# A change to a kernel

A Trainium2 kernel in raw Bass. Each change is traced through the code before it is run; then its result is given, and at the end why.

## The inputs

From the reference program:

~~~python
D_MODEL = 1024
BATCH = 1
SEQ = 1024
DEPTH = 1
DEC_BATCH = 8
DEC_SEQ = 8
PAST_LEN = 8192
PAGE_SIZE = 128
HEAD_DIM = 64
N_HEADS_A = D_MODEL // 128
WIDTH_A = N_HEADS_A * HEAD_DIM
WIDTH_B = D_MODEL - WIDTH_A
MIX_WIDTH = WIDTH_A + WIDTH_B
DILATED_BRANCHES = ((128, 1), (512, 4), (2048, 16))
WIN_MAX = 2048
CONV_WIDTH = 31
D_FF = 2816
N_MEM = 256
N_HEADS_X = 4
HEAD_DIM_X = D_MODEL // N_HEADS_X
EPS = 1e-6
kernel_name = 'hybrid_dilated_conformer_decoder_step'
_drawn_inputs = setup_inputs
def setup_inputs(seed: int = 0) -> dict:
    key = jax.random.key(seed)
    ks = iter(jax.random.split(key, 48))
    nrm = lambda shape, scale: jax.random.normal(next(ks), shape, jnp.float32) * scale
    gain = lambda shape: 1.0 + nrm(shape, 0.02)
    w_buf = min(WIN_MAX, PAST_LEN)
    L = DEPTH
    return {
        'x_prompt': nrm((BATCH, SEQ, D_MODEL), 1.0),
        'x_sample': nrm((DEC_BATCH, DEC_SEQ, D_MODEL), 1.0),
        'mem_prompt': nrm((BATCH, N_MEM, D_MODEL), 1.0),
        'cache_win_k': nrm((L, DEC_BATCH, w_buf, N_HEADS_A, HEAD_DIM), 1.0),
        'cache_win_v': nrm((L, DEC_BATCH, w_buf, N_HEADS_A, HEAD_DIM), 1.0),
        'cache_conv': nrm((L, DEC_BATCH, CONV_WIDTH - 1, WIDTH_B), 0.5),
        'cache_mem_k': nrm((L, DEC_BATCH, N_MEM, N_HEADS_X, HEAD_DIM_X), 1.0),
        'cache_mem_v': nrm((L, DEC_BATCH, N_MEM, N_HEADS_X, HEAD_DIM_X), 1.0),
        'ffn1_norm': gain((L, D_MODEL)),
        'ffn1_gate': nrm((L, D_MODEL, D_FF), D_MODEL ** -0.5),
        'ffn1_up': nrm((L, D_MODEL, D_FF), D_MODEL ** -0.5),
        'ffn1_down': nrm((L, D_FF, D_MODEL), D_FF ** -0.5),
        'mix_norm': gain((L, D_MODEL)),
        'w_in': nrm((L, D_MODEL, 3 * WIDTH_A + 2 * WIDTH_B), D_MODEL ** -0.5),
        'conv_w': nrm((L, CONV_WIDTH, WIDTH_B), CONV_WIDTH ** -0.5),
        'conv_b': nrm((L, WIDTH_B), 0.02),
        'conv_ln_g': gain((L, WIDTH_B)),
        'conv_ln_b': nrm((L, WIDTH_B), 0.02),
        'w_out': nrm((L, MIX_WIDTH, D_MODEL), MIX_WIDTH ** -0.5),
        'xattn_norm': gain((L, D_MODEL)),
        'mem_norm': gain((L, D_MODEL)),
        'w_cq': nrm((L, D_MODEL, N_HEADS_X * HEAD_DIM_X), D_MODEL ** -0.5),
        'w_ck': nrm((L, D_MODEL, N_HEADS_X * HEAD_DIM_X), D_MODEL ** -0.5),
        'w_cv': nrm((L, D_MODEL, N_HEADS_X * HEAD_DIM_X), D_MODEL ** -0.5),
        'w_co': nrm((L, N_HEADS_X * HEAD_DIM_X, D_MODEL), (N_HEADS_X * HEAD_DIM_X) ** -0.5),
        'ffn2_norm': gain((L, D_MODEL)),
        'ffn2_gate': nrm((L, D_MODEL, D_FF), D_MODEL ** -0.5),
        'ffn2_up': nrm((L, D_MODEL, D_FF), D_MODEL ** -0.5),
        'ffn2_down': nrm((L, D_FF, D_MODEL), D_FF ** -0.5),
        'final_norm': gain((D_MODEL,)),
    }
def setup_inputs(seed=0):
    import zlib
    import numpy as np
    out = dict(_drawn_inputs(seed))
    spreads = {}
    factors = {'ffn1_norm': 6.81,
     'mix_norm': 2.694,
     'conv_b': 3.682,
     'conv_ln_g': 50.52,
     'conv_ln_b': 59.304,
     'xattn_norm': 23.089,
     'mem_norm': 8.644,
     'ffn2_norm': 26.368,
     'final_norm': 25.104,
     'cache_win_k': 2.756,
     'cache_win_v': 3.339}
    for name, (base, spread) in spreads.items():
        noise = np.random.default_rng([zlib.crc32(name.encode()), seed]).standard_normal(out[name].shape)
        drawn = base * np.exp(spread * noise) if base else spread * noise
        out[name] = __import__('jax').numpy.asarray(drawn.astype(out[name].dtype))
    for name, factor in factors.items():
        out[name] = (out[name] * factor).astype(out[name].dtype)
    return out
~~~

## The kernel

This version passes the check below. Parts that the changes do not touch are left out, as marked.

~~~python
from collections import defaultdict
from contextlib import ExitStack
import concourse.bass as bass
import numpy as np
from concourse import mybir
F32 = mybir.dt.float32
F32R = mybir.dt.float32r
ALU = mybir.AluOpType
ACT = mybir.ActivationFunctionType
AX = mybir.AxisListType
P = 128
D = 1024
KT = D // P
SEQ, NB, TS = 1024, 8, 8
TSAMP = NB * TS
T = SEQ + TSAMP
CHUNKS = [(0, 384), (384, 384), (768, T - 768)]
NC = len(CHUNKS)
# ... lines 19 to 22 left out
CT = WA // P
CONVW = 31
PAD = CONVW - 1
NMEM, HX, HDX = 256, 4, 256
# ... lines 27 to 33 left out
QT = SEQ // P
MT = NMEM // P
# ... lines 36 to 73 left out
def decoder_layer(nc, I, O):
    ctx = ExitStack()
    def sem(name):
        return ctx.enter_context(nc.semaphore(name))
    def alloc(stack, name, shape, dt=F32):
        return stack.enter_context(nc.sbuf_tensor(name, shape, dt))
    z = nc.dram_tensor("z_scratch", (20 * P, T), F32).ap()
    zx = nc.dram_tensor("zx_scratch", (KT * P, T), F32).ap()
    mix = nc.dram_tensor("mix_scratch", (KT * P, T), F32).ap()
    mixx = nc.dram_tensor("mixx_scratch", (KT * P, T), F32).ap()
# ... lines 84 to 88 left out
    ident = alloc(ctx, "ident", [P, P])
# ... lines 90 to 97 left out
    with ExitStack() as g:
# ... lines 99 to 131 left out
        with ExitStack() as f:
            stage = alloc(f, "stage", [P, 4, T])
            xq = [alloc(f, "xq0", [P, 2, SEQ])]
            xk = alloc(f, "xk", [P, 2, 2, NMEM])
            xv = alloc(f, "xv", [P, 2, 2, HDX])
        with ExitStack() as f:
            mixin = alloc(f, "mixin", [P, NC, KT, 384])
        with ExitStack() as f:
            U = alloc(f, "U", [P, CT, T])
# ... lines 141 to 160 left out
    with ExitStack() as g:
# ... lines 162 to 169 left out
        kc = alloc(g, "kc", [P, 2, SEQ])
        vc = alloc(g, "vc", [P, 2, SEQ])
# ... lines 172 to 175 left out
        oT = alloc(g, "oT", [P, 2, SEQ])
        stat = alloc(g, "stat", [P, 4, 3, 2])
        O2 = alloc(g, "O2", [P, 2, 2, HD])
    with ExitStack() as g:
        Kw.append(alloc(g, "Kw1", [P, OB + RB, WA]))
# ... lines 181 to 187 left out
        halves = alloc(g, "halves", [P, H * TS])
        sstat = alloc(g, "sstat", [P, 8])
        mix0 = alloc(g, "mix0", [P, MIX0])
        Vw = alloc(g, "Vw", [P, 2, OB + RB, WA])
        oS = alloc(g, "oS", [P, CT, NB, TS])
# ... lines 193 to 212 stand in the diff
    w_hi = sem("w_hi")
    w_split = sem("w_split")
    unit_done = sem("unit_done")
    row_done = sem("row_done")
    met = sem("met")
    phase_end = sem("phase_end")
    OUT = O
# ... lines 220 to 231 left out
    class Sems:
        def __init__(self, tag, shared=None, base=None):
            self.tag, self.made, self.base = tag, {} if shared is None else shared, defaultdict(int, base or {})
# ... lines 235 to 238 left out
    S = {n: Sems(n) for n in ("st", "mk", "conv", "pa", "sa", "xa", "xs")}
# ... lines 240 to 256 left out
        S[n] = Sems("g", shared, base)
# ... lines 258 to 274 left out
    mem_c = {n: I[f"cache_mem_{n}"].rearrange("o b (p j) h e -> (o b) p j (h e)", j=2) for n in "kv"}
# ... lines 276 to 354 left out
    def arrive(eng):
        eng.drain().then_inc(phase_end, 1)
    def barrier(eng, n):
        eng.drain().then_inc(phase_end, 1)
        eng.wait_ge(phase_end, 3 * n)
    @block.sync
    def _(sp):
        def load_unit(parity, split_needed, src, dst=None):
            sp.wait_ge(w_split, split_needed)
            sp.dma_start(raw[:, parity] if dst is None else dst, src).then_inc(raw_full[parity], 16)
        def ffn_loads(name):
            u0 = UNIT[name]
            gate, up, down = W[f"{name}_gate"], W[f"{name}_up"], DOWN[f"{name}_down"]
            with sp.Fori(0, FG) as i:
                for j in range(6):
                    if j < 4:
                        src = (gate, up)[j % 2][:, :, bass.ds(i * (2 * P) + (j // 2) * P, P)]
                        dst = None
                    else:
                        src = down[bass.ds(i * (2 * P) + (j - 4) * P, P), :]
                        dst = raw[:, j % 2].rearrange("p k n -> p (k n)")
                    load_unit(j % 2, i * 6 + (u0 + j + 1), src, dst)
# ... lines 377 to 379 left out
        def col_loads(name, first=0):
            u0, n = UNIT[name] + first, dict(plan)[name] - first
            with sp.Fori(0, n // 4) as i:
                for j in range(4):
                    load_unit(j % 2, i * 4 + (u0 + j + 1), W[name][:, :, bass.ds(i * (4 * P) + (first + j) * P, P)])
        def in_loads():
            u0 = UNIT["w_in"]
            with sp.Fori(0, CT // 2) as i:
                for j in range(4):
                    load_unit(j % 2, i * 4 + (u0 + j + 1),
                              W["w_in"][:, :, bass.ds(i * (2 * P) + (3 * CT + j // 2 + CT * (j % 2)) * P, P)])
# ... lines 391 to 398 stand in the diff
                             .rearrange("(k p) t -> p k t", p=P)).then_inc(s[name], 16)
        L = S["load"]
        def load_tile(m):
            n, t = tile_rows(m), m - MT
            src = mem_tok[m * P:m * P + n, :] if m < MT else x_tok[t * P:t * P + n, :] if t < QT else xs_tok
            sp.dma_start(tokens_of(m), src).then_inc(L[f"in{group_of(m)}"], 16)
# ... lines 405 to 408 left out
        sp.dma_start(mem_gain[:], I["mem_norm"].to_broadcast([P, D])).then_inc(S["mk"]["gain"], 16)
# ... lines 410 to 417 left out
        for name, c0, n in rows:
# ... lines 419 to 435 left out
        with sp.Fori(0, H // 4) as i:
            for p in range(2):
                sp.wait_ge(A["s_full"], i * WN + WP * (p + 1))
                for dst, r0 in ((vT, 2 * CT), (kTp, CT), (qT, 0)):
                    sp.dma_start(dst[:, p], z[bass.ds(i * (2 * P) + (r0 + p) * P, P), 0:SEQ]).then_inc(A[f"in{p}"], 16)
# ... lines 441 to 447 left out
        for dst, r0 in ((Qall, 0), (Kall, CT)):
            sp.dma_start(dst[:], z[r0 * P:(r0 + CT) * P, SEQ:T].rearrange("(k p) t -> p k t", p=P)
                         ).then_inc(B["qk_in"], 16)
        def load_rows(dst, n, b, done):
            c = win_c[n][bass.ds(b, 1), :, :].rearrange("b w e -> (b w) e")
            old = c[0:OLD, :].rearrange("(n g s r) e -> n g s (r e)", g=32, s=8, r=2)
            for n_ in range(OB // 2):
                sp.dma_start(dst[:, 2 * n_:2 * n_ + 2, :], old[n_, :, 0:4]).then_inc(done, 16)
            sp.dma_start(dst[:, OB:OB + RB, :], c[OLD:WBUF, :].rearrange("(p r) e -> p r e", r=RB)).then_inc(done, 16)
        def load_keys(b, slot):
            load_rows(Kw[slot], "k", b, B[f"k{slot}"])
        def load_values(b, slot, row):
            sp.wait_ge(B["v_used"], b + 1)
            load_rows(Vw[:, slot], "v", b, B[f"v{slot}"])
            sp.dma_start(Vn[:, slot], win_s["v"][bass.ds(row, TS), :]).then_inc(B[f"v{slot}"], 16)
        load_keys(0, 0)
        sp.wait_ge(phase_end, 3 * 5)
        with sp.Fori(0, NB // 2 - 1) as i:
            for q in range(2):
                sp.wait_ge(B["s_full"], i * 2 + (q + 2))
                load_keys(i * 2 + (q + 1), (q + 1) % 2)
                load_values(i * 2 + q, q, i * (2 * TS) + q * TS)
        sp.wait_ge(B["s_full"], NB)
        load_keys(NB - 1, 1)
# ... lines 472 to 486 stand in the diff
            sp.dma_start(xq[h % 2][:], zx[h * HDX:(h + 1) * HDX, 0:SEQ].rearrange("(k p) t -> p k t", p=P)
                         ).then_inc(X[f"in{h % 2}"], 16)
        def load_memory(h):
            sp.dma_start(xk[:, h % 2], mkT[h * HDX:(h + 1) * HDX, :].rearrange("(k p) t -> p k t", p=P)
                         ).then_inc(X[f"in{h % 2}"], 16)
            sp.dma_start(xv[:, h % 2], mem_o["v"][:, :, h * HDX:(h + 1) * HDX]).then_inc(X[f"in{h % 2}"], 16)
        sp.wait_ge(M["h"], M.base["h"] + NC * KT)
        for h in range(2):
            load_memory(h)
        col_loads("w_cq")
        for n in QUEUES[:2]:
            sp.wait_ge(NX[n], NX.base[n] + 32)
        load_queries(0)
        sp.wait_ge(phase_end, 3 * 8)
# ... lines 501 to 526 stand in the diff
        ffn_loads("ffn2")
        F = S["fin"]
        yp = OUT["y_prompt"].rearrange("b t d -> (b t) d")
        for t in range(QT + 1):
            n = P if t < QT else TSAMP
            sp.wait_ge(F["tok"], F.base["tok"] + 2 * (t + 1))
            dst = yp[t * P:t * P + n, :] if t < QT else OUT["y_sample"].rearrange("b t d -> (b t) d")
            sp.dma_start(dst, ytok[0:n, t, :]).then_inc(F["out0"], 16)
        sp.wait_ge(F["out0"], F.base["out0"] + 16 * (QT + 1))
    @block.gpsimd
    def _(pool):
        pool.memset(ident[:], 0.0).then_inc(setup_done, 1)
# ... lines 539 to 541 left out
        pool.affine_select(out=ident[:], in_=ident[:], compare_op=ALU.not_equal, fill=1.0, base=0,
                           pattern=[[-1, P]], channel_multiplier=1).then_inc(setup_done, 1)
        pool.sem_inc(w_split, 2)
        def split(parity, full, m, hi, lo, slot_sem, slot_need, hi_here=True):
            pool.wait_ge(raw_full[parity], full)
            pool.wait_ge(slot_sem, slot_need)
            pool.sem_inc(met, 1)
# ... lines 549 to 552 left out
        def ffn_split(name, phase):
            u0, c0, r0 = UNIT[name], COL[name], ROW[name]
            with pool.Fori(0, FG) as i:
                for j in range(6):
# ... lines 557 to 559 left out
                    else:
                        pool.wait_ge(phase_end, 3 * phase)
# ... lines 562 to 569 left out
        def sort_classes():
            A = S["pa"]
            with pool.Fori(0, H // 4) as i:
                for p in range(2):
                    pool.wait_ge(A[f"in{p}"], i * 64 + 64)
                    pool.sem_inc(met, 1)
                    pool.tensor_copy(qs[:, p].rearrange("c (t r j) -> c t r j", r=DIL, j=FAR),
                                     qT[:, p].rearrange("c (t j r) -> c t r j", r=DIL, j=FAR)).then_inc(A["sorted"], 1)
                    for src, dst in ((kTp, kc), (vT, vc)):
                        if p == 0 and dst is kc:
                            pool.wait_ge(phase_end, 3 * 4)
                        if p == 0 and dst is vc:
                            pool.wait_ge(S["conv"]["obst"], 16 * NC)
                            pool.sem_inc(met, 1)
                        pool.tensor_copy(dst[:, p].rearrange("c (r s) -> c r s", r=DIL),
                                         src[:, p].rearrange("c (s r) -> c r s", r=DIL)).then_inc(A["sorted"], 1)
# ... lines 586 to 593 left out
    def _(pe):
        pe.sem_inc(unit_done, SLOTS)
        pe.sem_inc(row_done, 2)
        pe.sem_inc(S["pa"]["s_full"], WN)
# ... lines 598 to 715 left out
        L, Z, C, M = S["load"], S["st"], S["conv"], S["mk"]
# ... lines 717 to 753 left out
        def kv_tokens(j):
            src = (kvT, vvT)[j]
# ... lines 756 to 847 left out
        with pe.Fori(0, H // 4) as i:
# ... lines 849 to 907 left out
            def turn_output(n):
                pe.wait_ge(A["scaled"], i * WN + (n + 1))
                pe.sem_inc(met, 1)
                pe.transpose(ps[:, 6 + n % 2, P:2 * P], O2[:, n % 2].rearrange("p h e -> p (h e)"), ident[:]
                             ).then_inc(A["o_full"], 1)
# ... lines 913 to 933 left out
        barrier(pe, 5)
        B = S["sa"]
        pe.sem_inc(B["s_full"], 2)
        pe.sem_inc(B["v_used"], 2)
        pe.wait_ge(B["qz"], 2)
        with pe.Fori(0, NB // SQ) as i:
            def bank_of(j):
                pe.wait_ge(B[("t_freea", "t_freed")[j % 2]], i * (SJ // 2) + (j // 2 + 1))
                return j % 2
            def evacuated(j):
                pe.wait_ge(B[("t_freea", "t_freed")[j % 2]], i * (SJ // 2) + (j // 2 + 2))
            def key_group(q, g):
# ... lines 946 to 951 left out
                mm.then_inc(B["t_full"], 1)
            def scores(q, k):
# ... lines 954 to 971 left out
                if last:
                    mm.then_inc(B["s_full"], 1)
            def probabilities(q, part):
# ... lines 975 to 978 left out
                pe.sem_inc(met, 1)
# ... lines 980 to 983 left out
                mm.then_inc(B["t_full"], 1)
# ... lines 985 to 994 left out
            def turn_output(q):
                pe.wait_ge(B["ov"], i * SQ + (q + 1))
                pe.wait_ge(B["o_free"], i * (2 * SQ) + (2 * q + 1))
                pe.sem_inc(met, 1)
# ... lines 999 to 1026 left out
        X, NX = S["xa"], S["nx"]
        pe.sem_inc(X["o_full"], XN)
        with pe.Fori(0, HX // 2) as i:
            def xscores(n):
# ... lines 1031 to 1037 left out
                mm.then_inc(X["s_full"], 1)
            def xturn(n):
                pe.wait_ge(X["p"], i * XN + (n + 1))
                pe.wait_ge(X["t_free"], i * XN + (n + 1))
                for k in range(2):
                    mm = pe.transpose(ps[:, 2 + n % 2, k * P:(k + 1) * P], Xb[:, n % 3, k * P:(k + 1) * P], ident[:])
                mm.then_inc(X["t_full"], 1)
            def xvalues(n):
# ... lines 1046 to 1048 left out
                for d in range(2):
                    for k in range(2):
                        mm = pe.matmul(ps[:, 4 + n % 2, d * P:(d + 1) * P], xv[:, p, k, d * P:(d + 1) * P],
                                       XT[:, n % 2, k, :], start=(k == 0), stop=(k == 1))
                mm.then_inc(X["o_full"], 1)
# ... lines 1054 to 1058 left out
                if n + 2 < XN:
                    xscores(n + 2)
                xturn(n)
                if n >= 1:
                    xvalues(n - 1)
# ... lines 1064 to 1115 stand in the diff
        def turn_out(t):
            n, c = P if t < QT else TSAMP, min(t // 3, NC - 1)
            pe.wait_ge(N2["res"], N2.base["res"] + NC * KT * (FG - 1) + 4 + KT * (c + 1))
            if t in (2, 3, 4, 5, 8):
                pe.wait_ge(F["tok"], F.base["tok"] + 2 * ((t if t < 6 else 6) - 1))
            for h in range(2):
                for k in range(4):
                    mm = pe.transpose(ps[0:n, y_bank(t) + h, k * P:(k + 1) * P], x[:, 4 * h + k, t * P:t * P + n],
                                      ident[:])
# ... lines 1125 to 1132 left out
    def _(act):
        def norm(s, chunks, src, sqt, rst, tbt, hit, split=True):
            for what, c, m in norm_order(len(chunks)):
                c0, n = chunks[c]
                if what == "sq":
# ... lines 1138 to 1140 left out
                    act.activation(sqt[:, j % 4, 0:n], src[:, m, c0:c0 + n], ACT.Square).then_inc(s["sq"], 1)
# ... lines 1142 to 1144 left out
                elif what == "tile" and split:
                    j = c * KT + m
                    act.wait_ge(s["t"], s.base["t"] + j + 1)
                    act.copy(hit[:, m, c0:c0 + n], tbt[:, j % 3, 0:n]).then_inc(s["hi"], 1)
        def ffn(name, s):
            c0_ = COL[name]
            def groups(i):
# ... lines 1152 to 1160 left out
                def hi(j):
# ... lines 1162 to 1164 left out
                    act.copy(hidh[:, f, c0:c0 + n], ht[:, j % 2, 0:n]).then_inc(s["hhi"], 1)
# ... lines 1166 to 1173 left out
        def store_proj(name, s, stg, nunits, first, dst):
            with act.Fori(0, nunits // 4) as i:
                for w in range(4):
                    act.wait_ge(s[f"st{w % 2}"], s.base[f"st{w % 2}"] + i * 32 + 16 * (w // 2 + 1))
                    for c, (c0, n) in enumerate(CHUNKS):
# ... lines 1179 to 1183 left out
                        act.copy(stg[:, w % 2, c0:c0 + n], ps[:, j % 4, 0:n]).then_inc(s["free"], 1)
# ... lines 1185 to 1189 left out
        def gate_units(s):
            C = S["conv"]
# ... lines 1192 to 1210 left out
        def tap_samples(k):
            C = S["conv"]
# ... lines 1213 to 1223 left out
        def ln_squares():
            C, N = S["conv"], S["ln"]
# ... lines 1226 to 1229 left out
        def ln_roots():
            C, N = S["conv"], S["ln"]
# ... lines 1232 to 1234 left out
        def ln_end():
            C = S["conv"]
            for c, (c0, n) in enumerate(CHUNKS):
# ... lines 1238 to 1242 left out
                act.dma_start(mix[CT * P:KT * P, c0:c0 + n].rearrange("(k p) t -> p k t", p=P), ya[:, :, c0:c0 + n]
                              ).then_inc(C["obst"], 16)
        def store_units(s):
            for u in range(3 * CT):
                w = u % 4
                act.wait_ge(s[f"st{w % 2}"], s.base[f"st{w % 2}"] + 16 * (u // 2 + 1))
                for c, (c0, n) in enumerate(CHUNKS):
# ... lines 1250 to 1253 left out
                    act.copy(stage3[:, w % 2, c0:c0 + n], ps[:, (w * NC + c) % 4, 0:n]).then_inc(s["free"], 1)
# ... lines 1255 to 1260 left out
                if u == 3 * CT - 2:
                    ln_roots()
        def split_input(s):
            for c, (c0, n) in enumerate(CHUNKS):
                kn = KT // len(MIX[c])
# ... lines 1266 to 1271 stand in the diff
                w, c = divmod(j, NC)
                c0, n = CHUNKS[c]
                act.wait_ge(s["free"], s.base["free"] + 4 + j + 1)
                if j >= 7:
                    act.wait_ge(sn["var"], sn.base["var"] + j - 6)
                dst = sums[:, c, 0:n] if w == 0 else sq[:, j % 4, 0:n]
                act.activation(dst, x[:, w, c0:c0 + n], ACT.Square).then_inc(sn["sq"], 1)
# ... lines 1279 to 1281 left out
            for what, c, k in tail_order():
                c0, n = CHUNKS[c]
                if what == "add":
                    square(NC * (KT - 1) + c)
                elif what == "root":
                    act.wait_ge(sn["summed"], sn.base["summed"] + c + 1)
                    act.activation(rs[:, c, 0:n], ps[:, 5 + c, 0:n], ACT.Sqrt, bias=eps, scale=1.0 / D
                                   ).then_inc(sn["std"], 1)
                elif what == "tile":
                    j = c * KT + k
                    act.wait_ge(sn["t"], sn.base["t"] + j + 1)
                    act.copy(hh[:, k, c0:c0 + n], ps[:, 4 + j % 2, 0:n]).then_inc(sn["hi"], 1)
        def store_queries(s):
            with act.Fori(0, KT // 4) as i:
                for c, (c0, n) in enumerate(CHUNKS):
                    for w in range(4):
# ... lines 1298 to 1303 left out
                        act.copy(stage[:, w, c0:c0 + n], ps[:, w, 0:n]).then_inc(s["free"], 1)
# ... lines 1305 to 1310 left out
        L, Z, M, N1 = S["load"], S["st"], S["mk"], S["n1"]
# ... lines 1312 to 1322 left out
        def x_hi(j):
# ... lines 1324 to 1326 left out
            act.copy(hh[:, k, c0:c0 + n], ps[:, scaled_bank(j), 0:n]).then_inc(N1["hi"], 1)
        def kv_out(u):
            act.wait_ge(unit_done, SLOTS + u + 1)
            act.copy((kvT, vvT)[u // 8][:, u % 8, :], ps[:, u % 4, 0:NMEM]).then_inc(M["kv_free"], 1)
            if u == 7:
                act.wait_ge(M["kv_free"], 8)
                act.dma_start(mkT.rearrange("(k p) t -> p k t", p=P), kvT[:]).then_inc(M["mkst"], 16)
        def kv_tokens(j):
            if j == 1:
                act.wait_ge(M["kvst"], 16)
            for g_ in range(4):
                t, h = divmod(g_, 2)
                act.wait_ge(M["tok_t"], 4 * j + g_ + 1)
                act.copy(kvtok[:, t, 512 * h:512 * h + 512], ps[:, 6 + g_ % 2, :]).then_inc(M["tok"], 1)
            act.wait_ge(M["tok"], 4 * j + 4)
            act.dma_start(mem_o["kv"[j]], kvtok[:]).then_inc(M["kvst"], 16)
# ... lines 1343 to 1353 left out
        for k in range(KT):
            act.copy(mh[:, k, :], ps[:, k // 2, k % 2 * NMEM:(k % 2 + 1) * NMEM]).then_inc(Z["mhi"], 1)
# ... lines 1356 to 1375 left out
        barrier(act, 1)
        ffn("ffn1", S["n1"])
        act.wait_ge(M["mkst"], 16)
        act.wait_ge(M["kvst"], 32)
        barrier(act, 2)
# ... lines 1381 to 1384 left out
        C = S["conv"]
        for k in range(CT):
            act.wait_ge(C["ut"], k + 1)
            act.copy(ucs[0:PAD, 0, k * P:(k + 1) * P], ps[0:PAD, 4 + k, 0:P]).then_inc(C["ucs"], 1)
# ... lines 1389 to 1391 left out
        act.dma_start(new_conv_p, ucs[0:PAD, 0, :]).then_inc(C["ucst"], 16)
        act.dma_start(new_conv_s, ucs[:, 1:3, :]).then_inc(C["ucst"], 16)
        A = S["pa"]
        for a in range(2):
            act.wait_ge(A["tok_t"], a + 1)
            act.copy(kvs[:, a, :], ps[0:TSAMP, 6 + a, :]).then_inc(A["tok_e"], 1)
# ... lines 1398 to 1406 left out
        with act.Fori(0, H // 4) as i:
            tf = [0]
            def evac(dst):
                act.wait_ge(A["t_full"], i * WT + (tf[0] + 1))
# ... lines 1411 to 1414 left out
            def tokens(kind, p, half):
                if kind == "v" and half == 0:
                    act.wait_ge(A["kst"], i * 64 + (32 + 32 * p))
                dst = {"f": vfar[:, p], "v": vtok[:, p], "k": ktok}[kind]
                evac(dst[:, 4 * half:4 * half + 4, :])
                if half == 1 and kind != "f":
                    act.wait_ge(A["t_free"], i * WT + (tf[0] + 2))
                    act.dma_start(win_p[kind][:, :, bass.ds(i * (2 * P) + p * P, P)], dst[:]).then_inc(A["kst"], 16)
# ... lines 1423 to 1428 left out
            def store(p):
                act.wait_ge(A["o_free"], i * WN + (2 + WP * (p + 1)))
                act.dma_start(mix[bass.ds(i * (2 * P) + p * P, P), 0:SEQ], oT[:, p]).then_inc(A[f"ost{p}"], 16)
# ... lines 1432 to 1451 left out
        for p in range(2):
            act.wait_ge(A[f"ost{p}"], 16 * (H // 4) + 16)
        act.wait_ge(A["tokst"], 32)
        act.wait_ge(C["ucst"], 32)
        barrier(act, 5)
        B = S["sa"]
        act.sem_inc(B["t_freea"], 1)
        with act.Fori(0, NB // SQ) as i:
            def key_evac(q, g):
                j = key_job(q, g)
                w = 2 * P if g % 3 == 2 else 4 * P
                act.wait_ge(B["t_full"], i * SJ + (j + 1))
                act.copy(Kc[:, g % 6, 0:w], ps[:, 0, 0:w]).then_inc(B["t_freea"], 1)
# ... lines 1465 to 1468 left out
            def prob_evac(q):
                act.wait_ge(B["t_full"], i * SJ + (prob_job(q) + 1))
                act.copy(PTs[:, 0:4, :], ps[:, 0, :].rearrange("p (k c) -> p k c", c=P)).then_inc(B["t_freea"], 1)
            def value_evac(q):
                act.wait_ge(B["v_used"], i * SQ + (q + 3))
                act.copy(OV[:], ps[:, 6, :]).then_inc(B["ov"], 1)
# ... lines 1475 to 1495 left out
        X = S["xa"]
        act.sem_inc(X["t_free"], 2)
        act.sem_inc(X["e"], 2)
        with act.Fori(0, HX // 2) as i:
            def xexp(n):
                act.wait_ge(X["m"], i * XN + (n + 1))
                act.activation(Xb[:, n % 3, :], ps[:, n % 2, 0:NMEM], ACT.Exp, bias=xstat[:, n % 4, 1:2],
                               scale=HDX ** -0.5, accum_out=xstat[:, n % 4, 2:3]).then_inc(X["e"], 1)
            def xstore(p):
                act.wait_ge(X["o_free"], i * XN + (2 + QT * (p + 1)))
                act.dma_start(mixx[bass.ds(i * (2 * HDX) + p * HDX, HDX), 0:SEQ].rearrange("(k p) t -> p k t", p=P),
                              xo[:, p]).then_inc(X[f"ost{p}"], 16)
            xexp(0)
            xexp(1)
            for n in range(XN):
                act.wait_ge(X["t_full"], i * XN + (n + 1))
                if n >= 2:
                    act.wait_ge(X["o_full"], i * XN + (XN + n - 1))
                act.copy(XT[:, n % 2], ps[:, 2 + n % 2, 0:2 * P].rearrange("p (k c) -> p k c", c=P)
                         ).then_inc(X["t_free"], 1)
                if n + 2 < XN:
                    xexp(n + 2)
                if n == QT + 3:
                    xstore(0)
            xstore(1)
# ... lines 1521 to 1546 stand in the diff
        ffn("ffn2", S["n2"])
        F, Y = S["fin"], S["ys"]
        def y_squares(t):
            n = P if t < QT else TSAMP
            for h in range(2):
# ... lines 1552 to 1557 left out
        def y_root(t):
            n = P if t < QT else TSAMP
            act.wait_ge(Y["var"], Y.base["var"] + t + 1)
            act.activation(ystat[0:n, 3, t:t + 1], ystat[0:n, 2, t:t + 1], ACT.Sqrt, bias=eps[0:n], scale=1.0 / D
# ... lines 1562 to 1566 left out
    def _(dve):
        def norm(s, chunks, src, sqt, rst, tbt, gain, hit, lot, split=True):
# ... lines 1569 to 1785 left out
        for what, k, t in conv_order():
# ... lines 1787 to 1795 left out
            else:
                bank = 4 + 2 * (k % 2)
                acc = ps[:, bank:bank + 2, :].rearrange("p b c -> p (b c)")
                src, dst, w = U[:, k, t:t + SEQ], acc if t < CONVW - 1 else ya[:, k, 0:SEQ], taps[:, k, t:t + 1]
# ... lines 1800 to 1808 left out
        for c, (c0, n) in enumerate(CHUNKS):
# ... lines 1810 to 1821 left out
        for c, (c0, n) in enumerate(CHUNKS):
# ... lines 1823 to 1825 left out
        for c, (c0, n) in enumerate(CHUNKS):
# ... lines 1827 to 1837 left out
        with dve.Fori(0, H // 4) as i:
            def mask(n, h):
# ... lines 1840 to 1843 left out
                if h == 0:
                    dve.wait_ge(A["s_full"], i * WN + (WN + n + 1))
                dve.sem_inc(met, 1)
# ... lines 1847 to 1858 left out
            def output(n):
                p, t = wsteps[n]
                if n % WP == 0:
                    dve.wait_ge(A[f"ost{p}"], i * 16 + 16)
                dve.wait_ge(A["o_full"], i * WN + (n + 1))
# ... lines 1864 to 1878 left out
        barrier(dve, 5)
        B = S["sa"]
        dve.sem_inc(B["t_freed"], 1)
        dve.sem_inc(B["o_free"], 1)
        dve.sem_inc(B["s_free"], 2)
        dve.tensor_tensor(halves[:], ident[:, 0:64], ident[:, 64:P], ALU.add).then_inc(B["qz"], 1)
# ... lines 1885 to 1888 left out
        with dve.Fori(0, NB // SQ) as i:
            def queries(q):
                dve.wait_ge(B["s_full"], i * SQ + (q + 2))
# ... lines 1892 to 1898 left out
            def key_evac(q, g):
                j = key_job(q, g)
                w = 2 * P if g % 3 == 2 else 4 * P
                dve.wait_ge(B["t_full"], i * SJ + (j + 1))
                dve.tensor_copy(Kc[:, g % 6, 0:w], ps[:, 1, 0:w]).then_inc(B["t_freed"], 1)
            def swap(dst, src, need):
                for half in range(2):
                    dve.tensor_copy(sstat[64 * half:64 * half + 64, dst:dst + 1],
                                    sstat[64 - 64 * half:128 - 64 * half, src:src + 1]).then_inc(B["mx"], 1)
                dve.wait_ge(B["mx"], need)
            def mask(q):
                dve.wait_ge(B["s_full"], i * SQ + (q + 3))
                dve.sem_inc(met, 1)
# ... lines 1912 to 1926 left out
            def output(q):
                dve.wait_ge(B["ot"], i * SQ + (q + 1))
                for hf in range(2):
                    rows_ = slice(64 * hf, 64 * hf + 64)
                    src = ps[rows_, 7, 0:CT * 80].rearrange("p (k c) -> p k c", c=80)[:, :, hf * TS:(hf + 1) * TS]
                    dve.tensor_copy(oS[rows_, :, bass.ds(i * SQ + q, 1), :].rearrange("p k o t -> p k (o t)"), src
                                    ).then_inc(B["o_free"], 1)
            def prob_evac(q):
                dve.wait_ge(B["t_full"], i * SJ + (prob_job(q) + 2))
                dve.tensor_copy(PTs[:, 4, :], ps[:, 1, 0:P])
                dve.tensor_copy(PTs[0:TS, HB, :], ps[0:TS, 1, P:2 * P]).then_inc(B["t_freed"], 1)
# ... lines 1938 to 1959 left out
        X = S["xa"]
        dve.sem_inc(X["o_free"], 2)
        for p in range(2):
            dve.sem_inc(X[f"ost{p}"], 16)
        with dve.Fori(0, HX // 2) as i:
            def xmax(n):
                dve.wait_ge(X["s_full"], i * XN + (n + 1))
                dve.tensor_reduce(xstat[:, n % 4, 0:1], ps[:, n % 2, 0:NMEM], AX.X, ALU.max).then_inc(X["mx"], 1)
# ... lines 1968 to 1970 left out
            def xnorm(n):
# ... lines 1972 to 1974 left out
                dve.tensor_scalar(Xb[:, n % 3, :], Xb[:, n % 3, :], xstat[:, n % 4, 3:4], None, ALU.mult
                                  ).then_inc(X["p"], 1)
            def xout(n):
                p, t = xsteps[n]
                if t == 0:
                    dve.wait_ge(X[f"ost{p}"], i * 16 + 16)
                dve.wait_ge(X["o_full"], i * XN + (XN + n + 1))
# ... lines 1982 to 1992 left out
                    xout(n - 1)
            xout(XN - 1)
        Y = S["xs"]
        dve.sem_inc(Y["t_freed"], 1)
        dve.sem_inc(Y["oe"], 1)
# ... lines 1998 to 2030 stand in the diff
            n = P if t < QT else TSAMP
            dve.wait_ge(Y["ssq"], Y.base["ssq"] + 2 * t + 2)
            dve.tensor_tensor(ystat[0:n, 2, t:t + 1], ystat[0:n, 0, t:t + 1], ystat[0:n, 1, t:t + 1], ALU.add
                              ).then_inc(Y["var"], 1)
        def y_out(t):
            n = P if t < QT else TSAMP
# ... lines 2037 to 2079 left out
~~~

## The check

Each version is built for the chip and then run in the instruction-level simulator with its race detector on. The run must end, and the outputs must be finite and agree with the reference within bounds. A version can fail by a data race, a semaphore race, a deadlock, NaN or inf, wrong values, a read of memory that it has not written, or a refusal by the build. The simulator fills memory that was never written with NaN and refuses most reads of bytes that still belong to an earlier tile.

## Change 1, to the kernel above

~~~diff
--- before.py
+++ after.py
@@ -193,20 +193,29 @@
     ahead.close()
     with ExitStack() as g:
         xq.append(alloc(g, "xq1", [P, 2, SEQ]))
-        Xb = alloc(g, "Xb", [P, 3, NMEM])
-        XT = alloc(g, "XT", [P, 2, 2, P])
         xo = alloc(g, "xo", [P, 2, 2, SEQ])
+        cKT = alloc(g, "cKT", [P, 4, KT, NMEM])
+        Xs = alloc(g, "Xs", [P, 5 * NMEM])
         xstat = alloc(g, "xstat", [P, 4, 4])
-        cq = alloc(g, "cq", [P, KT, TSAMP])
-        cqc = alloc(g, "cqc", [P, 4, KT, HX * TS])
-        cK = alloc(g, "cK", [P, 2, 2, D])
-        cV = alloc(g, "cV", [P, 4, 2, D])
-        cKT = alloc(g, "cKT", [P, 4, KT, NMEM])
         cS = alloc(g, "cS", [P, NMEM])
         cstat = alloc(g, "cstat", [P, 4])
-        cO = xq[1][:, 0, :]
-        cPT = XT[:, 0]
-        co = Xb[:, 0:2, :].rearrange("p a (k b t) -> p (a k) b t", b=NB, t=TS)
+        below = alloc(g, "below", [P, CT * NB * (PAD + TS) + 2 * KT * T - 6 * SEQ - 4 * KT * NMEM - 6 * NMEM - 20])
+        cV = alloc(g, "cV", [P, 4, 2, D])
+        mix_end = alloc(g, "mix_end", [P, NC * KT * 384 - 8 * D])
+        cK = alloc(g, "cK", [P, 2, 2, D])
+        cqc = alloc(g, "cqc", [P, 4, KT, HX * TS])
+        cq = alloc(g, "cq", [P, KT, TSAMP])
+        Xb = Xs[:, 0:3 * NMEM].rearrange("p (a n) -> p a n", n=NMEM)
+        XT = Xs[:, 3 * NMEM:5 * NMEM].rearrange("p (a k c) -> p a k c", a=2, k=2)
+        cO = Xs[:, 0:D]
+        cPT = XT[:, 1]
+    with ExitStack() as g:
+        cV1 = [alloc(g, "cV12", [P, 2, D]), alloc(g, "cV10", [P, 2, D]), alloc(g, "cV11", [P, 2, D])]
+        under = alloc(g, "under", [P, 4 * KT * NMEM + 6 * NMEM + 20])
+        cV1.append(alloc(g, "cV13", [P, 2, D]))
+        cV1 = cV1[1:3] + cV1[0:1] + cV1[3:]
+        def values_of(n):
+            return cV[:, n] if n < 4 else cV1[n - 4]
     ps = ctx.enter_context(nc.psum_tensor("ps", [P, 8, 512], F32))
     setup_done = sem("setup_done")
     raw_full = [sem("raw_full0"), sem("raw_full1")]
@@ -391,8 +400,8 @@
             with sp.Fori(0, 3 * CT // 4) as i:
                 for j in range(4):
                     load_unit(j % 2, i * 4 + (u0 + 2 * CT + j + 1), W["w_in"][:, :, bass.ds(i * (4 * P) + j * P, P)])
-        def load_mix(s, src, c):
-            c0, n = CHUNKS[c]
+        def load_mix(s, src, c, n):
+            c0 = CHUNKS[c][0]
             kn = KT // len(MIX[c])
             for q, name in enumerate(MIX[c]):
                 sp.dma_start(mixin[:, c, q * kn:(q + 1) * kn, 0:n], src[q * kn * P:(q + 1) * kn * P, c0:c0 + n]
@@ -472,15 +481,15 @@
         for b in (NB - 2, NB - 1):
             load_values(b, b % 2, b * TS)
         M = S["so"]
-        load_mix(M, mix, 0)
+        load_mix(M, mix, 0, CHUNKS[0][1])
         sp.wait_ge(B["v_used"], NB + 1)
-        load_mix(M, mix, 1)
+        load_mix(M, mix, 1, CHUNKS[1][1])
         sp.wait_ge(B["v_used"], NB + 2)
         sp.wait_ge(B["o_free"], 1 + 2 * NB)
         sp.dma_start(mix[0:CT * P, SEQ:T].rearrange("(k p) t -> p k t", p=P),
                      oS[:].rearrange("p k b t -> p k (b t)")).then_inc(B["ost"], 16)
         sp.wait_ge(B["ost"], 16)
-        load_mix(M, mix, 2)
+        load_mix(M, mix, 2, CHUNKS[2][1])
         col_loads("w_out", SLOTS)
         X, NX = S["xa"], S["nx"]
         def load_queries(h):
@@ -501,26 +510,46 @@
         for n in QUEUES:
             sp.wait_ge(NX[n], NX.base[n] + 48)
         load_queries(1)
+        Y = S["xs"]
+        def load_sample_keys(n):
+            if n >= 2:
+                sp.wait_ge(Y["t_full"], 4 * (n - 1))
+            sp.dma_start(cK[:, n % 2], mem_c["k"][n:n + 1].rearrange("b p j e -> p (b j) e")
+                         ).then_inc(Y[f"k{n % 2}"], 16)
+        def load_sample_values(n):
+            sp.dma_start(values_of(n).rearrange("p j e -> p (j e)"),
+                         mem_c["v"][n:n + 1].rearrange("b p j e -> (b p) (j e)")
+                         ).then_inc(Y["v"] if n < 4 else X["in0"], 16)
+        sp.dma_start(cq[:], zx[:, SEQ:T].rearrange("(k p) t -> p k t", p=P)).then_inc(Y["q_in"], 16)
+        for n in range(2):
+            load_sample_keys(n)
         for h in range(2, HX):
             sp.wait_ge(X["o_full"], XN + QT * (h - 1))
             load_queries(h)
             load_memory(h)
+        for n in (0, 1):
+            load_sample_values(n)
         first_loads("w_co")
-        Y = S["xs"]
         sp.wait_ge(X["o_full"], XN + QT * HX)
-        sp.dma_start(cq[:], zx[:, SEQ:T].rearrange("(k p) t -> p k t", p=P)).then_inc(Y["q_in"], 16)
-        with sp.Fori(0, 2) as i:
-            for b in range(4):
-                sp.wait_ge(Y["t_full"], i * 16 + (4 * b + 4))
-                sp.dma_start(cK[:, b % 2], mem_c["k"][bass.ds(i * 4 + b, 1)].rearrange("b p j e -> p (b j) e")
-                             ).then_inc(Y[f"k{b % 2}"], 16)
-            sp.wait_ge(Y["o_full"], i + 1)
-            sp.dma_start(cV[:].rearrange("p b j e -> p b (j e)"),
-                         mem_c["v"][bass.ds(i * 4, 4)].rearrange("b p j e -> p b (j e)")).then_inc(Y["v"], 16)
+        load_sample_keys(2)
+        for n in (2, 3):
+            load_sample_values(n)
+        load_sample_keys(3)
+        for n in (7, 6):
+            load_sample_values(n)
+        load_sample_keys(4)
+        for p in range(2):
+            sp.wait_ge(X[f"ost{p}"], 16 * (HX // 2) + 16)
+        load_sample_values(4)
+        load_sample_keys(5)
+        load_sample_values(5)
+        load_sample_keys(6)
+        load_sample_keys(7)
         M = S["sc"]
-        sp.wait_ge(phase_end, 3 * 9)
+        sp.wait_ge(Y["o_full"], 2)
         for c in range(NC):
-            load_mix(M, mixx, c)
+            load_mix(M, mixx, c, CHUNKS[c][1] if c < NC - 1 else SEQ - CHUNKS[c][0])
+        sp.wait_ge(Y["o_full"], 3)
         sp.dma_start(gain[:], I["final_norm"].unsqueeze(0).to_broadcast([P, D])
                      ).then_inc(S["fin"]["small"], 16)
         col_loads("w_co", SLOTS)
@@ -1064,52 +1093,66 @@
             xvalues(XN - 1)
         Y = S["xs"]
         pe.sem_inc(Y["s_full"], 2)
-        pe.sem_inc(Y["t_full"], 8)
         pe.sem_inc(Y["o_full"], 1)
-        with pe.Fori(0, 2) as i:
-            def turn_keys(b):
-                pe.wait_ge(Y[f"k{b % 2}"], i * 32 + 16 * (b // 2 + 1))
-                for m in range(4):
-                    pe.wait_ge(Y[("t_freea", "t_freed")[m % 2]], i * 8 + (b * 2 + m // 2 + 1))
-                    for k in range(2):
-                        for j in range(2):
-                            mm = pe.transpose(ps[:, m % 2, k * 256 + j * P:k * 256 + (j + 1) * P],
-                                              cK[:, b % 2, j, (2 * m + k) * P:(2 * m + k + 1) * P], ident[:])
-                    mm.then_inc(Y["t_full"], 1)
-            def pair_scores(b0):
-                pe.wait_ge(Y["t_freea"], i * 8 + (b0 * 2 + 5))
-                pe.wait_ge(Y["t_freed"], i * 8 + (b0 * 2 + 5))
-                if b0 == 0:
-                    pe.wait_ge(Y["qc"], i * 4 + 4)
-                    pe.wait_ge(Y["e"], i + 1)
-                for k in range(KT):
-                    for b in (b0, b0 + 1):
-                        mm = pe.matmul(ps[32 * b:32 * b + 32, 2, 0:NMEM], cqc[:, b, k, :], cKT[:, b, k, :],
-                                       start=(k == 0), stop=(k == KT - 1))
-                mm.then_inc(Y["s_full"], 2)
-            for b in range(3):
-                turn_keys(b)
-            pair_scores(0)
-            turn_keys(3)
-            pair_scores(2)
+        def turn_keys(n):
+            pe.wait_ge(Y[f"k{n % 2}"], 16 * (n // 2 + 1))
+            for m in range(4):
+                pe.wait_ge(Y[("t_freea", "t_freed")[m % 2]], 2 * n + m // 2 + 1)
+                for k in range(2):
+                    for j in range(2):
+                        mm = pe.transpose(ps[:, m % 2, k * 256 + j * P:k * 256 + (j + 1) * P],
+                                          cK[:, n % 2, j, (2 * m + k) * P:(2 * m + k + 1) * P], ident[:])
+                mm.then_inc(Y["t_full"], 1)
+        def pair_scores(n):
+            pe.wait_ge(Y["t_freea"], 2 * n + 5)
+            pe.wait_ge(Y["t_freed"], 2 * n + 5)
+            if n % 4 == 0:
+                pe.wait_ge(Y["qc"], n + 4)
+                pe.wait_ge(Y["e"], n // 4 + 1)
+            for k in range(KT):
+                for b in (n % 4, n % 4 + 1):
+                    mm = pe.matmul(ps[32 * b:32 * b + 32, 2, 0:NMEM], cqc[:, b, k, :], cKT[:, b, k, :],
+                                   start=(k == 0), stop=(k == KT - 1))
+            mm.then_inc(Y["s_full"], 2)
+        def sample_values(i):
             pe.wait_ge(Y["p"], i + 1)
             for j in range(2):
                 mm = pe.transpose(ps[:, 3, j * P:(j + 1) * P], cS[:, j * P:(j + 1) * P], ident[:])
             mm.then_inc(Y["pt_full"], 1)
             pe.wait_ge(Y["pt"], i + 1)
-            pe.wait_ge(Y["v"], i * 16 + 16)
+            if i == 0:
+                pe.wait_ge(Y["v"], 64)
+            else:
+                pe.wait_ge(X["in0"], 16 * 3 * (HX // 2) + 64)
             for half in range(2):
                 for j in range(2):
                     for b in range(4):
                         mm = pe.matmul(ps[32 * b:32 * b + 32, 4 + half, :], cPT[:, j, 32 * b:32 * b + 32],
-                                       cV[:, b, j, 512 * half:512 * half + 512], start=(j == 0), stop=(j == 1))
+                                       values_of(4 * i + b)[:, j, 512 * half:512 * half + 512], start=(j == 0),
+                                       stop=(j == 1))
             mm.then_inc(Y["o_full"], 1)
-            pe.wait_ge(Y["ov"], i * 2 + 2)
+        def turn_sample_output(i):
+            pe.wait_ge(Y["ov"], 2 * i + 2)
             pe.wait_ge(Y["oe"], i * HX + 1)
             for k in range(KT):
                 mm = pe.transpose(ps[:, 6 + k // 4, (k % 4) * P:(k % 4 + 1) * P], cO[:, k * P:(k + 1) * P], ident[:])
             mm.then_inc(Y["ot"], 1)
-        barrier(pe, 9)
+        for n in range(3):
+            turn_keys(n)
+        pair_scores(0)
+        turn_keys(3)
+        pair_scores(2)
+        turn_keys(4)
+        sample_values(0)
+        turn_keys(5)
+        turn_sample_output(0)
+        turn_keys(6)
+        pair_scores(4)
+        turn_keys(7)
+        pair_scores(6)
+        sample_values(1)
+        turn_sample_output(1)
+        arrive(pe)
         out_proj("w_co", S["sc"], S["n2"])
         arrive(pe)
         F, N2 = S["fin"], S["n2"]
@@ -1266,6 +1309,9 @@
                 for k in range(KT):
                     if k % kn == 0:
                         act.wait_ge(s[MIX[c][k // kn]], s.base[MIX[c][k // kn]] + 16)
+                    if s is S["sc"] and c == NC - 1 and k == 0:
+                        act.wait_ge(S["xs"]["oe"], 2 * HX + 1)
+                        act.sem_inc(met, 1)
                     act.copy(hh[:, k, c0:c0 + n], mixin[:, c, k, 0:n]).then_inc(s["hi"], 1)
         def out_norm(s, sn):
             def square(j):
@@ -1521,26 +1567,26 @@
         Y = S["xs"]
         act.sem_inc(Y["t_freea"], 1)
         act.sem_inc(Y["e"], 1)
-        with act.Fori(0, 2) as i:
-            for b in range(4):
+        def keys_evac(n, m):
+            act.wait_ge(Y["t_full"], 4 * n + m + 1)
+            act.copy(cKT[:, n % 4, 2 * m:2 * m + 2, :], ps[:, 0, :].rearrange("p (k c) -> p k c", k=2)
+                     ).then_inc(Y["t_freea"], 1)
+        for i in range(2):
+            for n in (range(4), range(5, 8))[i]:
                 for m in (0, 2):
-                    act.wait_ge(Y["t_full"], i * 16 + (b * 4 + m + 9))
-                    act.copy(cKT[:, b, 2 * m:2 * m + 2, :], ps[:, 0, :].rearrange("p (k c) -> p k c", k=2)
-                             ).then_inc(Y["t_freea"], 1)
+                    keys_evac(n, m)
+            if i == 0:
+                keys_evac(4, 0)
             act.wait_ge(Y["m"], i + 1)
             act.activation(cS[:], ps[:, 2, 0:NMEM], ACT.Exp, bias=cstat[:, 1:2], scale=HDX ** -0.5,
                            accum_out=cstat[:, 2:3]).then_inc(Y["e"], 1)
+            if i == 0:
+                keys_evac(4, 2)
             act.wait_ge(Y["pt_full"], i + 1)
             act.copy(cPT[:], ps[:, 3, 0:2 * P].rearrange("p (k c) -> p k c", c=P)).then_inc(Y["pt"], 1)
             act.wait_ge(Y["o_full"], i + 2)
             act.copy(cO[:, 0:512], ps[:, 4, :]).then_inc(Y["ov"], 1)
-        act.wait_ge(Y["oe"], 2 * HX + 1)
-        act.dma_start(mixx[:, SEQ:T].rearrange("(k p) t -> p k t", p=P), co[:].rearrange("p k b t -> p k (b t)")
-                      ).then_inc(Y["ost"], 16)
-        for p in range(2):
-            act.wait_ge(X[f"ost{p}"], 16 * (HX // 2) + 16)
-        act.wait_ge(Y["ost"], 16)
-        barrier(act, 9)
+        arrive(act)
         split_input(S["sc"])
         arrive(act)
         out_norm(S["sc"], S["n2"])
@@ -1998,33 +2044,46 @@
         dve.memset(cqc[:], 0.0).then_inc(Y["qz"], 1)
         dve.wait_ge(Y["qz"], 1)
         dve.wait_ge(Y["q_in"], 16)
-        with dve.Fori(0, 2) as i:
-            dve.wait_ge(Y["s_full"], i * 4 + 2)
+        def sample_queries(i):
+            dve.wait_ge(Y["s_full"], 4 * i + 2)
             for h in range(HX):
                 dve.tensor_copy(cqc[:, :, 2 * h:2 * h + 2, h * TS:(h + 1) * TS],
-                                cq[:, 2 * h:2 * h + 2, bass.ds(i * 32, 32)].rearrange("p k (b t) -> p b k t", b=4)
+                                cq[:, 2 * h:2 * h + 2, 32 * i:32 * i + 32].rearrange("p k (b t) -> p b k t", b=4)
                                 ).then_inc(Y["qc"], 1)
-            for b in range(4):
+        def keys_evac(n, m):
+            dve.wait_ge(Y["t_full"], 4 * n + m + 1)
+            dve.tensor_copy(cKT[:, n % 4, 2 * m:2 * m + 2, :], ps[:, 1, :].rearrange("p (k c) -> p k c", k=2)
+                            ).then_inc(Y["t_freed"], 1)
+        sample_queries(0)
+        for i in range(2):
+            for n in (range(4), range(6, 8))[i]:
                 for m in (1, 3):
-                    dve.wait_ge(Y["t_full"], i * 16 + (b * 4 + m + 9))
-                    dve.tensor_copy(cKT[:, b, 2 * m:2 * m + 2, :], ps[:, 1, :].rearrange("p (k c) -> p k c", k=2)
-                                    ).then_inc(Y["t_freed"], 1)
+                    keys_evac(n, m)
             dve.wait_ge(Y["s_full"], i * 4 + 6)
             dve.tensor_reduce(cstat[:, 0:1], ps[:, 2, 0:NMEM], AX.X, ALU.max).then_inc(Y["mx"], 1)
             dve.wait_ge(Y["mx"], i + 1)
             dve.tensor_scalar(cstat[:, 1:2], cstat[:, 0:1], -(HDX ** -0.5), None, ALU.mult).then_inc(Y["m"], 1)
+            if i == 0:
+                keys_evac(4, 1)
             dve.wait_ge(Y["e"], i + 2)
             dve.reciprocal(cstat[:, 3:4], cstat[:, 2:3]).then_inc(Y["r"], 1)
             dve.wait_ge(Y["r"], i + 1)
             dve.tensor_scalar(cS[:], cS[:], cstat[:, 3:4], None, ALU.mult).then_inc(Y["p"], 1)
+            if i == 0:
+                keys_evac(4, 3)
+                sample_queries(1)
             dve.wait_ge(Y["o_full"], i + 2)
             dve.tensor_copy(cO[:, 512:D], ps[:, 5, :]).then_inc(Y["ov"], 1)
+            if i == 0:
+                keys_evac(5, 1)
+                keys_evac(5, 3)
             dve.wait_ge(Y["ot"], i + 1)
             for h in range(HX):
                 src = ps[:, 6 + h // 2, (h % 2) * 2 * P:(h % 2 + 1) * 2 * P].rearrange("p (k b c) -> p k b c", k=2, b=4)
-                dve.tensor_copy(co[:, 2 * h:2 * h + 2, bass.ds(i * 4, 4), :], src[:, :, :, h * TS:(h + 1) * TS]
+                dst = mixin[:, NC - 1, 2 * h:2 * h + 2, SEQ - 768 + 32 * i:SEQ - 768 + 32 * i + 32]
+                dve.tensor_copy(dst.rearrange("p k (b t) -> p k b t", t=TS), src[:, :, :, h * TS:(h + 1) * TS]
                                 ).then_inc(Y["oe"], 1)
-        barrier(dve, 9)
+        arrive(dve)
         add_proj("w_co", S["sc"], S["n2"], G_FFN2)
         F, Y = S["fin"], S["ys"]
         def y_variance(t):
~~~

### Trace

1. The diff, hunk by hunk.
- Allocation: one stack now holds xq1, xo, cKT, Xs, xstat, cS, cstat, below, cV, mix_end, cK, cqc, cq. Xb, XT, cO and cPT become views of Xs. A second stack holds cV12, cV10, cV11, under, cV13.
- `load_mix` gains a width n.
- SP: sample key and value loads are unrolled and moved earlier, `phase_end` 9 is replaced by `Y["o_full"]` waits, and the last chunk loads only 256 columns.
- PE: the sample loop is unrolled over n = 0..7, and barrier 9 becomes arrive.
- ACT: a wait on `oe` in split_input, unrolled evacuations, no mixx sample store.
- DVE: unrolled, and the output goes into `mixin[:, NC-1, ...]`.

2. Layout, in floats from the stack base. WA = 512 (N_HEADS_A 8 × 64), so CT = 4, T = 1088, NB·(PAD+TS) = 304. xq1 is 2048, xo 4096 (total 6·SEQ = 6144), cKT 8192, Xs 1280, xstat 16, cS 256, cstat 4. The sum is 15892. `below` = 4·304 + 2·8·1088 − 6144 − 8192 − 1536 − 20 = 1216 + 17408 − 15892 = 2732. So cV starts at about 18624, that is 1216 + 17408. The subtraction matches exactly: xstat 16 + cstat 4 = 20, and Xs + cS = 6·256.

3. cV is 8192, mix_end = 9216 − 8192 = 1024, so cV plus mix_end covers 9216 = NC·KT·384, the size of mixin. The intent is that cV overlays mixin, with cK after it. Whether the base of mixin equals base + 18624 rests on omitted lines 99 to 131. cK, cqc and cq then lie after mixin.

4. Does cV over mixin clash with the new DVE write? mixin chunk 2 starts at 2·8·384 = 6144, up to 9216. cV[:, 3] spans 6144 to 8192, and cV[:, 2] spans 4096 to 6144. DVE writes columns 256 to 320 of chunk 2 for i = 0 during the first trip, after `Y["ot"]` ≥ 1. The first `turn_sample_output(0)` follows `sample_values(0)`, whose last matmul raises o_full to 2; ACT and DVE wait for o_full ≥ 2 before `ov`, and PE waits for ov ≥ 2 before `ot`. So cV[:, 0:4] is fully read before the first `oe` write. The second-group values live in cV1, outside cV. This suspicion closes by `dve.wait_ge(Y["o_full"], i + 2)`.

5. The cV load over mixin: does anything still read mixin? split_input of "so" by ACT precedes; SP loads values 0 and 1 after its own `phase_end` 8 wait and after `X["o_full"]` ≥ XN + QT·2, which PE raises after ACT's t_free, and ACT's copies in the attention follow its so-phase work. Those are ordered if barrier 8 covers split_input, as the passing code needed before writing its own buffers there.

6. cV1: cV12 at 0 to 2048 (xq1), cV10 at 2048 to 4096, cV11 at 4096 to 6144 (both xo), under = 8192 + 1536 + 20 = 9748 giving 15892, then cV13 at about 15892 to 17940. `below` is about 15892 to 18624, so cV13 fits. The order list: cV1[1:3] + cV1[0:1] + cV1[3:] = [cV10, cV11, cV12, cV13]. values_of(4) = xo[0], (5) = xo[1], (6) = xq1, (7) = below.

7. Loads 7, 6 are issued after `X["o_full"]` ≥ XN + QT·HX. With XN = 16 and PE adding XN first, the total is 16 + 32 = 48: all xvalues done. xq1 is read by xscores earlier on PE; matmuls complete in order, so xq1 is free. Loads 4 and 5 follow waits on ost0 and ost1 ≥ 48: DVE adds 16 and two stores add 32, 48 in total. The xo stores are done. Closed by that line.

8. `X["in0"]` semaphore: the base load count per even h is 3 DMAs (queries, xk, xv), two even heads, 16·3·2 = 96. Four second-group values add 64, to 160. PE waits 160, all of them. All earlier waits on in0 are met before the new increments, since o_full 48 precedes them. No ambiguous meeting.

9. `Y["v"]` gets four DMAs, 64 in all, and PE waits 64. Keys: k0 gets n = 0, 2, 4, 6; wait 16·(n//2 + 1). Load 2 waits t_full ≥ 4, so at most one DMA is outstanding per semaphore: load n needs keys n−2 transposed, meaning PE passed the wait. t_full ≥ 4(n−1) for n = 2 is 4 (keys 0 done), n = 7 is 24 (keys 5 done). Old initial `sem_inc(t_full, 8)` is gone and ACT/DVE now wait 4n + m + 1 without the 8, which agrees.

10. SP blocking order against PE: load 3 waits t_full 8 (keys 1), load 4 waits 12 (keys 2), load 5 waits 16 (keys 3), load 6 waits 20, load 7 waits 24. PE: keys 0–2, pair 0, keys 3, pair 2, keys 4, sample_values(0) needing v 64 (loaded before), keys 5 needs load 5 after t_full 16. No cycle. sample_values(1) needs values 4 to 7, all issued before. SP then waits o_full ≥ 2: init 1 plus sample_values(0).

11. PE bank reuse: turn_keys(n), m waits 2n + m//2 + 1 of t_freea (init 1). For n = 0, m = 0: 1; m = 2: 2 = one evacuation. Pair_scores(0) waits 5 = keys 0 and 1 evacuated; correct. pair_scores(4) waits 13: keys 4, 5, all twelve evacuations. pair_scores(n) for n = 4 also waits qc 8 and e 2. DVE's qc: two sample_queries of 4 = 8. Good.

12. Does keys_evac(4) overwrite cKT[:, 0] before pair 0 has read it? ACT's keys_evac(4, 0) waits t_full 17. PE turn_keys(4) follows pair_scores(0) and pair_scores(2) on PE; matmuls complete in program order by the Trainium skill's TensorE page, so t_full 17 implies the scores are done. Slots 1–3 for n = 5 to 7 likewise.

13. ACT trips: keys 0–3, keys 4 m 0, exp, keys 4 m 2, pt copy, cO copy, then i = 1: keys 5, 6, 7. DVE: keys 0–3, reduce, keys 4 m 1, recip, mult, keys 4 m 3, queries(1), cO, keys 5, ot outputs, keys 6, 7. PE turn_keys(4) m 2 needs t_freea 10 = 1 + 8 + 1, given by ACT's keys_evac(4, 0), before exp; m 3 needs t_freed 10, from DVE's keys_evac(4, 1) after `m`. Exp needs `m`, set before that. DVE's evac (4, 1) needs only t_full 18. sample_values(0) needs `p`, after e 2. turn_keys(5) m 0 needs t_freea 11, ACT's (4, 2) evac before pt. No loop. turn_sample_output(0) comes after keys 5 transposes, which need ACT's (5, 0) evac for m = 2: t_freea 12. ACT does (5, 0) after its cO copy; that needs o_full 2 only. DVE (5, 1) after its cO copy. Fine.

14. sample_queries(1) waits s_full 6: 2 + 2 + 2 = pairs 0 and 2 done, so cqc is free.

15. cO = Xs[:, 0:1024]; XT[:, 1] spans 768 + 256 = 1024 to 1280. cPT is that, so cO (0 to 1024) covers Xb and XT[:, 0], disjoint from cPT. Does the last xturn still read them? XT[:, 1] is read by xvalues(15) before sample work on PE. `.rearrange` of size 512 as (a 2, k 2, c 128) is right. cO i = 1 copy waits o_full 3, after PE's turn_sample_output(0), so the cO reads are done.

16. cKT at 6144 and cS at fixed places were attention-free; cKT does not overlap Xs. cqc memset and cq load: cq is loaded after `wait NX 48`, after `phase_end` 24. cq, cqc and cK lie past mixin at base + 27840. Prior tenants there (`stage` of w_cq's store, 4·1088, or `xk`, `xv`, which live in another left-out stack) cannot be placed. NX 48 shows the queue stores finished.

17. split_input's last chunk: mixin[:, 2, :, 0:256] comes from mixx columns 768 to 1024, and samples from DVE. SP's load after `o_full` ≥ 2: cV reads done. mixx stores: ost0 and ost1 waited by SP itself. ACT waits `oe` ≥ 2·HX + 1 = 9: DVE init 1 + 8. The wait is at c = 2, k = 0, before the first copy reading 320 columns. Closed.

18. Does load_mix overlay something else live? Of the sample work's buffers, the mixin chunks lie over cV and mix_end. The gain load waits o_full 3, and the old phase 9 wait goes with it. `hh` written by split_input: its own readers were w_cq matmuls, long done; the buffers that share its bytes are not traced here.

19. Barrier 9 replaced by arrive: each still drains and increments once. PE's out_proj then writes PSUM banks; could DVE still read banks 6 and 7 for `oe`? Which banks out_proj starts with is left out; its matmuls need hh from split_input, and `s["free"]` base 4 suggests four banks 0–3. Square in out_norm reads x; root uses ps 5 + c (5 to 7), after all `summed`, which needs chunk 2's hi and hence oe 9. Banks 0–3: bank 2's exp, bank 3's pt copy are done before o_full 3. Banks 0 and 1 are evacuated. ACT copies cO from bank 4 and DVE from bank 5 before ov, before ot.

20. Does add_proj or FFN2 weight work reach the old buffers before others finish? ffn2 use of `phase_end` needs 3·10; counts still reach it, since arrive adds one per engine. An early arrive(phase 9) then arrive(phase 10): could `3·9` or `3·10` be met by one engine's double increments? Total after all arrive twice is 30, and no engine can supply a third early unless it passes phase 10, so 30 is sound if nobody arrives a third time first. Printed waits on 27 are gone from SP. ffn_split's `3 * phase` is printed without its argument.

21. Legality: the DVE read of bank 6 and 7 into SBUF, 3-D/4-D patterns like before; slice 32 wide with (b t), b = 4 in effect, t = 8, while src is b = 4, c = 8. Shapes match. `"b p j e -> p (b j) e"` on n:n+1 gives [P, 2, D]; `"(b p) (j e)"` gives [P, 2D]. Both fit.

22. Weighing: no fault follows from printed lines. The riskiest access is DVE's `oe` write into mixin over cV[:, 3], closed by `pe.wait_ge(Y["ov"], 2 * i + 2)` and by o_full. The hidden remainder is the overlay base and the first PSUM banks of out_proj. The forecast is a pass.

Verdict before the run: it passes the check (chance of passing: 73 in 100).

### Result

The version passed the check.

## Why change 1 passed

A near version failed with a data race:

~~~text
RaceCondition: Single-core race (core 0)
READ(xv) without proper synchronization with prior op WRITE(cK) that updates xs_k0 to 16, but this READ only waited on xs_k0 >= 0. The prior op is SDMA packets on HWDGE queue of SP (qSPDynamicHW) engines 0,1,2,3,4,5,6,7,8,9,10,11,12,13,14,15 (#250 on engine 0).
Prior Instruction I-539 :  SP DMACopy out=[dt.float32@cK_set:[[4096, 128], [1, 2048]]] in=[dt.float32@in_cache_mem_k_set:[[2048, 128], [1, 2048]]] queue=qSPDynamicHW mode=Copy oob_is_err=True cce_op=AluOpType.bypass single_packet=False ant_dge_precooked=True  update:S[xs_k0]+=16
[cut]
~~~

From that version to this one:

~~~diff
--- before.py
+++ after.py
@@ -200,5 +200,5 @@
         cS = alloc(g, "cS", [P, NMEM])
         cstat = alloc(g, "cstat", [P, 4])
-        below = alloc(g, "below", [P, CT * NB * (PAD + TS) + 2 * KT * T - 8 * SEQ - 4 * KT * NMEM - 6 * NMEM - 20])
+        below = alloc(g, "below", [P, CT * NB * (PAD + TS) + 2 * KT * T - 6 * SEQ - 4 * KT * NMEM - 6 * NMEM - 20])
         cV = alloc(g, "cV", [P, 4, 2, D])
         mix_end = alloc(g, "mix_end", [P, NC * KT * 384 - 8 * D])
~~~

The place most likely to break is `cK`. It is now loaded during prompt attention: `load_sample_keys(0)` and `(1)` come before the `for h in range(2, HX)` loop, so `xq0`, `xk` and `xv` are still live.

The line that keeps it right is `below`, with `- 6 * SEQ`. `xq1` is 2048 floats and `xo` 4096, together 6·1024. `below` is then 2732, `cV` starts at about 18624, and `cV` plus `mix_end` (9216) put `cK` at about 27840.

`stage`, `xq0`, `xk` and `xv` open the stack beside `mixin`, from the same base, since the two stacks are opened one after the other inside `g`. They take 4352 + 2048 + 1024 + 1024 = 8448, so `cK`, 9216 past that base if `cV` starts there (the lines that would show it are left out), clears them.

With `- 8 * SEQ`, `below` is 684 and everything after it drops by 2048. `cK` then starts about 7168 past that base, and `cK[:, 0]` covers about 7168 to 9216. `xv` is 7424 to 8448. That is the message's pair: the `xs_k0` DMA writes `cK` while a read of `xv` has waited for nothing on it.

`cV` does overlay those buffers. Its blocks 2 and 3 are loaded only after `sp.wait_ge(X["o_full"], XN + QT * HX)`, and blocks 0 and 1 lie within `stage`, behind the `NX` wait of 48. The deciding rule, that an early DMA may not land on live bytes, comes from the code's layout and the message.

On a chip. No chip run of this version is shown, and a pass in the simulator leaves that open.

The trace in hindsight. The forecast was right. Steps 2 and 3 did the deciding arithmetic, though the trace never tied it to `xv`.

Step 4 is false in "DVE writes columns 256 to 320 of chunk 2 for i = 0": the slice is 32 wide, so i = 0 writes 256 to 288.

Step 16 is false in "`xk`, `xv`, which live in another left-out stack": both are printed with `stage` and `xq0` in the stack beside `mixin`, and end at 8448, below 9216.

Step 19 is false in "after all `summed`": the root of chunk c waits only for `sn.base["summed"] + c + 1`, so the root of chunk 0 waits for one of the three.

Step 22 names the `oe` write as riskiest; the near run points to `cK` over `xv`.

Step 3's base of `mixin`, step 18's `hh` readers, step 19's PSUM banks and step 20's phase argument rested on left-out lines. The pass settles these doubts for the simulator only.

To carry over. When a load is moved earlier into a hand-laid overlay, add up the padding tile against the buffers before it, then compare the load's byte range with every buffer still live at that moment, including those in sibling stacks.
